# A change to a kernel

A Trainium2 kernel in raw Bass. Each change is traced through the code before it is run; then its result is given, and at the end why.

## The inputs

From the reference program:

~~~python
D_MODEL = 2048
BATCH = 1
SEQ = 256
DEPTH = 1
MIX_WIDTH = D_MODEL
GDN_WIDTH = MIX_WIDTH // 2
GDN_HEAD_DIM = 128
GDN_HEADS = GDN_WIDTH // GDN_HEAD_DIM
GDN_CHUNK = 64
CONV_WIDTH = 4
RG_WIDTH = MIX_WIDTH - GDN_WIDTH
RG_BLOCKS = 8
RG_BLOCK_DIM = RG_WIDTH // RG_BLOCKS
LRU_C = 8.0
N_GROUPS = 4
EXPERTS_PER_GROUP = 8
N_EXPERTS = N_GROUPS * EXPERTS_PER_GROUP
TOP_K = 2
EXPERT_FF = D_MODEL // 4
NORM_EPS = 1e-6
IN_COLS = 4 * GDN_WIDTH + 2 * GDN_HEADS + 2 * RG_WIDTH
kernel_name = "hymba_gdn_rglru_hmoe_block"
~~~

The reference program's inputs, by name, type and shape:

~~~text
x: float32 [1, 256, 2048]
norm_mix_w: float32 [1, 2048]
w_in: float32 [1, 2048, 6160]
gdn_conv_w: float32 [1, 4, 3072]
gdn_a_log: float32 [1, 8]
gdn_dt_bias: float32 [1, 8]
gdn_norm_w: float32 [1, 128]
rg_conv_w: float32 [1, 4, 1024]
rg_conv_b: float32 [1, 1024]
rg_w_rgate: float32 [1, 8, 128, 128]
rg_b_rgate: float32 [1, 1024]
rg_w_igate: float32 [1, 8, 128, 128]
rg_b_igate: float32 [1, 1024]
rg_lambda: float32 [1, 1024]
rg_norm_w: float32 [1, 1024]
w_out: float32 [1, 2048, 2048]
norm_ffn_w: float32 [1, 2048]
router_w_group: float32 [1, 2048, 4]
router_b_group: float32 [1, 4]
router_w_expert: float32 [1, 2048, 32]
router_b_expert: float32 [1, 32]
expert_w1: float32 [1, 32, 2048, 512]
expert_w3: float32 [1, 32, 2048, 512]
expert_w2: float32 [1, 32, 512, 2048]
norm_final_w: float32 [2048]
~~~

## The kernel

This version passes the check below. Parts that the changes do not touch are left out, as marked.

~~~python
from contextlib import ExitStack
import numpy as np
# ... lines 3 to 8 stand in the diff
ACT = mybir.ActivationFunctionType
AX = mybir.AxisListType
P = 128
D = 2048
T = 256
NT = T // P
KD = D // P
NH = 8
HD = 128
CH = 64
NC = T // CH
TAPS = 4
GW = NH * HD
NG = 4
EG = 8
NE = NG * EG
# ... lines 25 to 30 stand in the diff
GELU_C = 0.044715
GELU_S = 0.7978845608028654
HD2 = D // 2
NP = NE // 2
# ... lines 35 to 38 left out
C_TRI = C_LV + LEVELS * P
# ... lines 40 to 42 left out
C_SEL = C_GRP + NE
# ... lines 44 to 74 left out
        self.eng, self.sem, self.base, self.n = eng, sem, 0, 0
# ... lines 76 to 90 left out
def build(nc, ins, out, slots=SLOTS):
    (x, norm_mix_w, w_in, gdn_conv_w, gdn_a_log, gdn_dt_bias, gdn_norm_w, rg_conv_w, rg_conv_b, rg_w_rgate,
     rg_b_rgate, rg_w_igate, rg_b_igate, rg_lambda, rg_norm_w, w_out, norm_ffn_w, router_w_group,
     router_b_group, router_w_expert, router_b_expert, expert_w1, expert_w3, expert_w2, norm_final_w, const) = ins
    with ExitStack() as ctx:
        def sb(name, shape, dt=F32):
            return ctx.enter_context(nc.sbuf_tensor(name, shape, dt))
# ... lines 98 to 103 stand in the diff
        mixT = sb("mixT", [P, KD, T])
        cst = sb("cst", [P, C_END])
        ye = sb("ye", [P, 2, 1024])
        misc = sb("misc", [P, 2688])
        class Region:
            def __init__(self, ap, size):
                self.ap, self.size, self.at = ap, size, 0
            def take(self, *dims):
                n = int(np.prod(dims))
                a = self.ap[:, self.at:self.at + n]
                self.at += n
                assert self.at <= self.size, (self.at, self.size)
                if len(dims) == 1:
# ... lines 117 to 124 stand in the diff
        th = R1.take(3, T)
        nat = R1.take(2, NT, HD)
        rhs = R1.take(2, NT, HD)
# ... lines 128 to 142 stand in the diff
        xc = R2.take(T)
        gg = R2.take(T)
# ... lines 145 to 150 left out
        S = R3.take(HD)
        rgw = R3.take(2, P)
        prm = sb("prm", [P, NQ, NH])
# ... lines 154 to 156 left out
        mixw = sb("mixw", [P, KD])
        ss4 = sb("ss4", [P, 4])
        sd4 = sb("sd4", [P, 4])
        r4 = sb("r4", [P, 4])
        eps_c = sb("eps_c", [P, 2])
# ... lines 162 to 169 stand in the diff
        bar = R0.take(12, T)
        tkn = R0.take(4, NT, 16)
# ... lines 172 to 180 stand in the diff
        wffn = ye[:, :, :].rearrange("p a b -> p (a b)")
        rw = fw[:, 6144:6144 + KD * 36].rearrange("p (k n) -> p k n", k=KD)
        rb = fw[:, 6720:6756]
        R4 = Region(fw[:, 6756:8192], 1436)
        lg = R4.take(NT, 8)
        le = R4.take(NT, NE)
        lm = R4.take(NT, NE)
        oh = R4.take(2, NT, NE)
# ... lines 189 to 192 left out
        slot = R4.take(NT, NE + 2)
        gate = R4.take(NT, NE)
# ... lines 195 to 197 left out
        R5 = Region(mixT[:, :, :].rearrange("p a b -> p (a b)"), 4096)
        y_pair = ye[:, :, :]
        hs = R5.take(FF)
# ... lines 201 to 205 left out
        R6 = Region(hT[:, :, :].rearrange("p a b -> p (a b)"), 4096)
        xT = R6.take(KD, P)
        junk2 = R6.take(D)
        ident = cst[:, C_ID:C_ID + P]
        ones = cst[:, C_ONE:C_ONE + P]
        s_cst = sem("s_cst")
# ... lines 212 to 218 stand in the diff
        s_xss = sem("s_xss")
        s_xh = sem("s_xh")
        s_xT = sem("s_xT")
        s_hT = sem("s_hT")
        s_hTa = sem("s_hTa")
# ... lines 224 to 231 left out
        s_prm = sem("s_prm")
        s_proj = sem("s_proj")
# ... lines 234 to 236 left out
        s_evac = sem("s_evac")
# ... lines 238 to 277 left out
        s_rt = sem("s_rt")
        s_mix = sem("s_mix")
# ... lines 280 to 287 stand in the diff
        s_rw = sem("s_rw")
        s_hss = sem("s_hss")
# ... lines 290 to 323 left out
        w_in_v = w_in[0].rearrange("(k p) n -> p k n", p=P)
        BLOCK_COL = [0, GW, 2 * GW, 3 * GW, 4 * GW + 2 * NH, 5 * GW + 2 * NH]
        x_v = x[0].rearrange("(t p) d -> p t d", p=P)
        w_out_v = w_out[0].rearrange("(k p) n -> p k n", p=P)
# ... lines 328 to 330 left out
        def _(sp):
            sp.dma_start(xn, x_v).then_inc(s_x, 16)
            sp.dma_start(cst[:, :], const).then_inc(s_cst, 16)
            rv = [(vec[0:96, 0, :], gdn_conv_w[0].rearrange("j (b h p) -> (j b h) p", p=P, h=NH)),
# ... lines 335 to 343 left out
                sp.dma_start(to, of).then_inc(s_vec, 16)
            sp.dma_start(wba, w_in_v[:, :, 4 * GW:4 * GW + 2 * NH]).then_inc(s_wba, 16)
# ... lines 346 to 397 stand in the diff
                with sp.Fori(1, NE) as e:
                    for piece in range(6):
                        sp.wait_ge(s_ed, (r * NE + e - 1) * 6 + piece + 1)
                        load_expert(e, piece)
                with sp.If(r + 1 < rounds):
                    for piece in range(6):
                        sp.wait_ge(s_ed, (r * NE + NE - 1) * 6 + piece + 1)
                        load_expert(0, piece)
                sp.nop()
            for t in range(NT):
                sp.wait_ge(s_fin, t + 1)
                sp.dma_start(out_v[:, t], x2[:, t]).then_inc(s_out, 16)
            sp.wait_ge(s_out, 16 * NT)
        @block.tensor
        def _(pe):
            def mm(o, l, r, start, stop):
                return nc.tensor.matmul(o, l, r, start=start, stop=stop, skip_group_check=True)
# ... lines 415 to 420 left out
            for k2 in range(KD // 2):
                if k2 == 0:
                    pe.wait_ge(s_xh, NT)
                if k2 >= 4:
                    pe.wait_ge(s_hT if k2 % 2 == 0 else s_hTa, (k2 - 4) // 2 + 1)
                for k in range(2):
                    for t in range(NT):
                        l = tr(bank[k2 % 4][:, (k * NT + t) * P:(k * NT + t + 1) * P],
                               xn[:, t, (2 * k2 + k) * P:(2 * k2 + k + 1) * P])
                l.then_inc(s_xT, 1)
            pe.wait_ge(s_hT, 4)
            pe.wait_ge(s_hTa, 4)
            pe.wait_ge(s_wba, 16)
# ... lines 434 to 447 stand in the diff
            def heads(h, fill):
                pe.wait_ge(s_rgw, h * 32 + 32)
                pe.wait_ge(s_rx, h + 1)
                mm(bank[5][:, 0:T], rgw[:, 0, :], xc, True, True)
                mm(bank[5][:, T:], rgw[:, 1, :], xc, True, True).then_inc(s_rgmm, 1)
# ... lines 453 to 460 left out
                mm(bank[6][:, :], cst[0:16, C_ONE:C_ONE + P], rsel[:, :, :].rearrange("p a b -> p (a b)"), True, True)\
# ... lines 462 to 475 left out
                pe.wait_ge(s_atm, h * LEVELS + 1)
# ... lines 477 to 480 left out
                for lv in range(1, LEVELS):
                    pe.wait_ge(s_atm, h * LEVELS + lv + 1)
                    pe.wait_ge(s_T, h * LEVELS + lv)
# ... lines 484 to 487 left out
                    pe.wait_ge(s_Pc, h * (LEVELS - 1) + lv)
# ... lines 489 to 493 left out
                pe.wait_ge(s_T, h * LEVELS + LEVELS)
# ... lines 495 to 500 left out
                for c in range(NC):
                    t, lo = c // 2, c % 2 * CH
                    hi = lo + CH
                    l = mm(bank[5][lo:hi, 0:P], tt[lo:hi, t, 1, lo:hi], rhs[lo:hi, 0, t, :], True, c == 0)
                    if c:
                        pe.wait_ge(s_nw, h + 1)
                        pe.wait_ge(s_S, h * 3 + c)
                        l = mm(bank[5][lo:hi, 0:P], nwT[:, c * CH:(c + 1) * CH], S, False, True)
# ... lines 509 to 511 left out
                    if c < NC - 1:
                        mm(bank[4][:, 0:HD], kdec[lo:hi, t, :], vn[lo:hi, t, :], True, True)
                    if c:
                        pe.wait_ge(s_qg, h + 1)
                        mm(bank[7][:, c * CH:(c + 1) * CH], S, qg[:, c * CH:(c + 1) * CH], True, False)
                    mm(bank[7][:, c * CH:(c + 1) * CH], vn[lo:hi, t, :], aa[lo:hi, t, 0, lo:hi], c == 0, True)\
                        .then_inc(s_o, 1)
                    fill(3)
# ... lines 520 to 525 stand in the diff
            for q in range(4):
                for t in range(NT):
# ... lines 528 to 530 left out
            with pe.Fori(1, NH) as i:
                steps = project(i)
                def fill(n):
                    for _ in range(n):
                        next(steps, None)
# ... lines 536 to 566 stand in the diff
                    pe.wait_ge(s_hn, NT)
                    pe.wait_ge(s_x2, 4)
                if k2 >= 4:
                    pe.wait_ge(s_h2T if k2 % 2 == 0 else s_h2Ta, (k2 - 4) // 2 + 1)
                for k in range(2):
                    for t in range(NT):
# ... lines 573 to 579 stand in the diff
                for k in range(KD):
                    l = mm(bank[4][:, t * 64:t * 64 + NG + NE], hT[:, k, t * P:(t + 1) * P], rw[:, k, :],
                           k == 0, k == KD - 1)
            l.then_inc(s_lgt, 1)
            pe.wait_ge(s_oh, 1)
            for t in range(NT):
                for u in range(t + 1):
                    for q in range(2):
                        mm(bank[5][:, t * NE:(t + 1) * NE], cst[:, C_TRI:C_TRI + P] if u == t else ones,
                           oh[:, q, u, :], u == 0 and q == 0, u == t and q == 1)
            for u in range(NT):
                for q in range(2):
                    l = mm(bank[5][:, 2 * NE:3 * NE], ones, oh[:, q, u, :], u == 0 and q == 0, u == 1 and q == 1)
# ... lines 593 to 605 left out
            def combine(m):
# ... lines 607 to 609 left out
                for i in range(8):
# ... lines 611 to 613 left out
                    mm(bank[6 + i % 2][:, :], placeT[:, col // 2, t * P:(t + 1) * P],
                       y_pair[:, col // 2, col % 2 * 512:col % 2 * 512 + 512], True, True).then_inc(s_comb, 1)
            def pair(n, r, p, first):
# ... lines 617 to 619 left out
                for j in range(2):
                    e = pe.snap(n * 2 + j)
                    for half in range(2):
                        for which in range(2):
                            pe.wait_ge(s_ew[half * 2 + which], e * 16 + 16)
                        for k in range(KD // 2):
# ... lines 626 to 632 stand in the diff
                    pe.wait_ge(s_hs, e + 1)
                    for k in range(FC):
                        l = tr(bank[3][:, k * P:(k + 1) * P], hs[:, k * P:(k + 1) * P])
                    l.then_inc(s_HT, 1)
                    if j == 0 and not first:
# ... lines 638 to 646 left out
                        pe.wait_ge(s_yeD, n * 2 + 1)
                    pe.wait_ge(s_g, e + 1)
# ... lines 649 to 655 stand in the diff
                                l = mm(bank[4 + i][side * 64:side * 64 + 64, :], gT[:, k, :],
                                       w2[:, k % 2, col:col + 512], k == 0, k == FC - 1)
                        if k % 2:
                            l.then_inc(s_ed, 1)
            with pe.Fori(0, rounds) as r:
                pair(pe.snap(r * NP), r, 0, True)
                with pe.Fori(1, NP) as p:
# ... lines 663 to 665 left out
        def _(act):
# ... lines 667 to 669 left out
            for t in range(NT):
                link(act.activation(junk, xn[:, t], ACT.Square, accum_out=stat[:, t:t + 1]))
            act.activation(stat[:, 2:4], stat[:, 0:2], ACT.Sqrt, scale=1.0 / D, bias=eps_c[:, 0:1]).then_inc(s_xss, 1)
            act.wait_ge(s_par, 1)
            for k2 in range(1, KD // 2, 2):
                act.wait_ge(s_xT, k2 + 1)
                for k in range(2):
# ... lines 677 to 682 stand in the diff
            act.activation(lamt[:, 1], lamt[:, 0], ACT.Exp, scale=-1.0).then_inc(s_lex, 1)
            act.wait_ge(s_ba, 1)
# ... lines 685 to 690 left out
            def evac(h, b):
                act.wait_ge(s_proj, h * 6 + b + 1)
                src = bank[b % 2][:, 0:T]
# ... lines 694 to 703 stand in the diff
                act.wait_ge(s_sel, h + 1)
                act.activation(lru[:, 0], bank[5][:, 0:T], ACT.Tanh, scale=0.5, bias=ph_bias(0)).then_inc(s_ri, 1)
# ... lines 706 to 728 left out
                for lv in range(1, LEVELS):
                    act.wait_ge(s_P, h * LEVELS + lv + 1)
                    act.activation(pm, bank[3][:, T:].rearrange("p (t i) -> p t i", t=NT), ACT.Copy).then_inc(s_Pc, 1)
                    if lv == 2:
                        tanh_next(0)
                        evac_next(1)
                    if lv == 4:
                        tanh_next(1)
                evac_next(2)
                act.wait_ge(s_w, h + 1)
                act.activation(nwT, bank[6][:, 0:T], ACT.Copy, scale=-1.0).then_inc(s_nw, 1)
                for c in range(NC):
                    lo = c % 2 * CH
                    act.wait_ge(s_v, h * NC + c + 1)
                    act.activation(vn[lo:lo + CH, c // 2, :], bank[5][lo:lo + CH, 0:P], ACT.Copy).then_inc(s_vn, 1)
# ... lines 744 to 749 stand in the diff
                act.activation(sq[:, 0], bank[7][:, 0:T], ACT.Square).then_inc(s_sq, 1)
                act.wait_ge(s_nss, h + 1)
                act.activation(rr, bank[4][:, :].rearrange("p (a b) -> p a b", a=2), ACT.Sqrt,
                               scale=1.0 / HD, bias=eps_c[:, 0:1]).then_inc(s_rt, 1)
                evac_next(4)
                evac_next(5)
# ... lines 756 to 761 left out
            PER = 4
            with act.Fori(1, NH) as i:
# ... lines 764 to 770 stand in the diff
            act.activation(stat[:, 2:4], stat[:, 0:2], ACT.Sqrt, scale=1.0 / D, bias=eps_c[:, 0:1]).then_inc(s_hss, 1)
            for k2 in range(1, KD // 2, 2):
                act.wait_ge(s_h2mm, k2 + 1)
                act.activation(hT[:, 2 * k2:2 * k2 + 2, :], bank[k2 % 4][:, :].rearrange("p (k i) -> p k i", k=2),
                               ACT.Copy).then_inc(s_h2Ta, 1)
            act.wait_ge(s_gex, 1)
            for t in range(NT):
                act.activation(le[:, t, 0:NG], lg[:, t, 0:NG], ACT.Exp, bias=gts[:, t, 0:1],
# ... lines 779 to 783 left out
            with act.Fori(0, rounds) as r:
                with act.Fori(0, NP) as p:
                    n = act.snap(r * NP + p)
                    for q in (1, 3):
                        act.wait_ge(s_xg, n * 4 + q + 1)
                        act.activation(xT[:, q * 4:q * 4 + 4, :], bank[1][:, :].rearrange("p (k i) -> p k i", k=4),
                                       ACT.Copy).then_inc(s_xeA, 1)
                    for j in range(2):
                        e = act.snap(n * 2 + j)
                        act.wait_ge(s_ed, e * 6 + 4)
                        act.activation(hs, bank[2][:, :], ACT.Copy).then_inc(s_hs, 1)
# ... lines 795 to 812 left out
        def _(dve):
# ... lines 814 to 834 left out
            V.tensor_copy(prm[:, 0:Q_BR, :], bank[7][:, 0:Q_BR * NH].rearrange("p (q h) -> p q h", h=NH))
            V.tensor_scalar(prm[:, Q_BR:Q_LAM, :], bank[7][:, Q_BR * NH:Q_LAM * NH].rearrange("p (q h) -> p q h", h=NH),
# ... lines 837 to 841 left out
            for t in range(NT):
                V.tensor_scalar(xn[:, t], xn[:, t], stat[:, 4 + t:5 + t], None, ALU.mult).then_inc(s_xh, 1)
            for k2 in range(0, KD // 2, 2):
                dve.wait_ge(s_xT, k2 + 1)
                for k in range(2):
# ... lines 847 to 852 stand in the diff
            V.tensor_scalar(prm[:, Q_LAM, :], lamt[:, 4], -0.5 * 8.0, None, ALU.mult)
            B = [bar[0:16, i] for i in range(12)]
            dve.wait_ge(s_bath, 1)
            dve.wait_ge(s_alog, 32)
            link(V.tensor_scalar(B[9], B[0], 0.5, 0.5, ALU.mult, ALU.add))
            link(V.tensor_scalar(B[1], bank[4][0:16, 0:T], par16[0:16, 1:2], None, ALU.add))
# ... lines 859 to 864 left out
            link(V.tensor_tensor(B[5], B[4], B[6], ALU.add))
            link(V.tensor_scalar(B[6], B[5], par16[0:16, 3:4], None, ALU.mult))
            link(V.tensor_tensor_scan(B[8], cmask[0:16, :], B[6], 0.0, ALU.mult, ALU.add))
            link(V.tensor_copy(rows[:, 0], B[8]))
            b8 = B[8].rearrange("p (c i) -> p c i", c=NC)
            V.tensor_tensor(B[7].rearrange("p (c i) -> p c i", c=NC), b8[:, :, CH - 1:CH].broadcast_to([16, NC, CH]),
                            b8, ALU.subtract).then_inc(s_barow, 1)
            def conv_taps(h, o, src, q, step):
# ... lines 873 to 886 left out
                i.then_inc(step, 1)
            def params(h):
                link(V.tensor_copy(pc[:, 0:Q_BR], prm[:, 0:Q_BR, h]))
            def conv(h, b):
                dve.wait_ge(s_evac, h * 6 + b + 1)
                conv_taps(h, cq[:, b], th[:, b], b, s_conv)
            def silu(h, b):
                dve.wait_ge(s_th, h * 3 + b + 1)
                V.scalar_tensor_tensor(cq[:, b], th[:, b], 1.0, cq[:, b], ALU.add, ALU.mult).then_inc(s_silu, 1)
            def conv_rx(h):
                dve.wait_ge(s_evac, h * 6 + 5)
                conv_taps(h, xc, xr, "rx", s_rx)
            def silu_z(h):
                V.scalar_tensor_tensor(sz, thz, 1.0, zr, ALU.add, ALU.mult)
            def select(h):
                link(V.tensor_copy(ph[:, :], prm[:, :, h]))
# ... lines 903 to 909 stand in the diff
                for t in range(NT):
                    V.tensor_scalar(gexp[:, t], bank[6][:, t * P:(t + 1) * P], ph[:, Q_GC + t:Q_GC + t + 1], 0.0,
                                    ALU.subtract, ALU.min)
                V.tensor_tensor(bm, bank[6][:, T:].rearrange("p (t i) -> p t i", t=NT),
                                cst[:, C_MS:C_MS + P].rearrange("p (a i) -> p a i", a=1).broadcast_to([P, NT, P]),
                                ALU.mult).then_inc(s_diff, 1)
                dve.wait_ge(s_ri, h * 2 + 2)
                V.tensor_scalar(lru[:, 2], lru[:, 0], 1.0, ph[:, Q_LAM:Q_LAM + 1], ALU.add, ALU.mult).then_inc(s_la, 1)
                dve.wait_ge(s_ss, h + 1)
                link(V.reciprocal(r4[:, :], sd4[:, :]))
                V.tensor_tensor(nat.rearrange("p b t i -> p (b t) i"), bank[2][:, :].rearrange("p (q i) -> p q i", q=4),
                                r4[:, :].rearrange("p (q a) -> p q a", a=1).broadcast_to([P, 4, P]), ALU.mult)\
                    .then_inc(s_nat, 1)
                V.tensor_tensor(rhs[:, 0], bank[3][:, 0:T].rearrange("p (t i) -> p t i", t=NT),
                                ph[:, Q_VB:Q_VB + NT].rearrange("p (q a) -> p q a", a=1).broadcast_to([P, NT, P]),
# ... lines 925 to 928 left out
                V.scalar_tensor_tensor(lru[:, 5], lru[:, 4], 1.0, lru[:, 5], ALU.add, ALU.mult).then_inc(s_m2, 1)
# ... lines 930 to 935 left out
                V.tensor_tensor(aa.rearrange("p t b i -> p (t b i)"), bank[5][:, :],
                                dec.rearrange("p t b i -> p (t b i)"), ALU.mult).then_inc(s_aa, 1)
                pre(0)
                idb = ident.rearrange("p (a i) -> p a i", a=1).broadcast_to([P, NT, P])
                dve.wait_ge(s_atm, h * LEVELS + 1)
                link(V.tensor_tensor(tt[:, :, 1, :], idb, atm[:, 0], ALU.subtract))
                dve.wait_ge(s_P, h * LEVELS + 1)
                V.tensor_tensor(tt[:, :, 0, :], idb, bank[3][:, T:].rearrange("p (t i) -> p t i", t=NT),
                                ALU.subtract).then_inc(s_T, 1)
                link(V.scalar_tensor_tensor(lru[:, 1], lru[:, 1], 1.0, xc, ALU.add, ALU.mult))
                dve.wait_ge(s_mu, h + 1)
# ... lines 947 to 952 stand in the diff
                                    bank[2][:, :], ALU.subtract).then_inc(s_T, 1)
                    if lv == 2:
# ... lines 955 to 960 stand in the diff
                        V.tensor_copy(S, bank[4][:, 0:HD]).then_inc(s_S, 1)
                    else:
                        V.scalar_tensor_tensor(S, S, egb[:, c * CH + CH - 1:c * CH + CH], bank[4][:, 0:HD],
                                               ALU.mult, ALU.add).then_inc(s_S, 1)
                    if c == 0:
# ... lines 966 to 971 stand in the diff
                link(V.reciprocal(rr.rearrange("p a b -> p (a b)"), rr.rearrange("p a b -> p (a b)")))
                V.tensor_tensor(mixT[:, h, :], qg, rr[:, 0], ALU.mult).then_inc(s_mix, 1)
                V.scalar_tensor_tensor(mixT[:, h + NH, :], lru[:, 1], ph[:, Q_RGN:Q_RGN + 1], rr[:, 1],
                                       ALU.mult, ALU.mult).then_inc(s_mix, 1)
# ... lines 976 to 983 stand in the diff
            V.tensor_copy(prm[:, Q_GC:Q_GC + NT, :], tkn[:, 0, :, NH:])
            V.tensor_scalar(prm[:, Q_VB:Q_VB + NT, :], tkn[:, 1, :, 0:NH], 0.5, None, ALU.mult)
            V.tensor_copy(prm[:, Q_KDEC:Q_KDEC + NT, :], tkn[:, 3, :, NH:])
            V.tensor_tensor(prm[:, Q_KB:Q_KB + NT, :], tkn[:, 1, :, 0:NH], tkn[:, 2, :, NH:], ALU.mult)\
                .then_inc(s_prm, 1)
            dve.wait_ge(s_prm, 1)
            select(0)
            with dve.Fori(1, NH) as i:
                link.enter(i - 1, PER_DVE)
                def pre(n):
# ... lines 994 to 996 left out
                    elif n == 1:
                        silu(i, 0)
                        conv(i, 1)
                    elif n == 2:
                        silu(i, 1)
                    elif n == 3:
# ... lines 1003 to 1021 stand in the diff
            link(V.reciprocal(stat[:, 4:6], stat[:, 2:4]))
            for t in range(NT):
                V.scalar_tensor_tensor(hn[:, t], x2[:, t], stat[:, 4 + t:5 + t], wffn, ALU.mult, ALU.mult)\
                    .then_inc(s_hn, 1)
            for k2 in range(0, KD // 2, 2):
                dve.wait_ge(s_h2mm, k2 + 1)
                V.tensor_copy(hT[:, 2 * k2:2 * k2 + 2, :], bank[k2 % 4][:, :].rearrange("p (k i) -> p k i", k=2))\
# ... lines 1029 to 1031 left out
            rbb = rb.rearrange("p (a i) -> p a i", a=1).broadcast_to([P, NT, NG + NE])
            link(V.tensor_tensor(lg[:, :, 0:NG], lgp[:, :, 0:NG], rbb[:, :, 0:NG], ALU.add))
            link(V.tensor_tensor(le, lgp[:, :, NG:NG + NE], rbb[:, :, NG:], ALU.add))
# ... lines 1035 to 1084 left out
            def adds(m):
                for i in range(8):
# ... lines 1087 to 1089 left out
                    V.tensor_tensor(x2c, x2c, bank[6 + i % 2][:, :], ALU.add).then_inc(s_add[t], 1)
            def pair(n, p, first):
# ... lines 1092 to 1096 left out
                for j in range(2):
                    e = dve.snap(n * 2 + j)
                    dve.wait_ge(s_eth, e + 1)
                    V.scalar_tensor_tensor(eth, eth, 1.0, b3[:, :, 0:SLOTS], ALU.add, ALU.mult).then_inc(s_u, 1)
# ... lines 1101 to 1123 left out
            with dve.Fori(0, rounds) as r:
# ... lines 1125 to 1127 left out
                with dve.Fori(1, NP) as p:
                    pair(dve.snap(r * NP + p), p, False)
# ... lines 1130 to 1135 stand in the diff
                V.scalar_tensor_tensor(x2[:, t], x2[:, t], stat[:, 4 + t:5 + t], wfin, ALU.mult, ALU.mult)\
                    .then_inc(s_fin, 1)
        @block.gpsimd
        def _(pool):
            G = nc.gpsimd
            def heads(h):
                pool.wait_ge(s_exp, h * 2 + 2)
                mq = cst[:, C_MQ:C_MQ + P].rearrange("p (a i) -> p a i", a=1).broadcast_to([P, NT, P])
                G.tensor_tensor(dec[:, :, 0, :], gexp, mq, ALU.mult).then_inc(s_dec, 1)
                G.tensor_tensor(dec[:, :, 1, :], gexp, bm, ALU.mult).then_inc(s_dec, 1)
                pool.wait_ge(s_nat, h + 1)
                for o, q in ((rhs[:, 1], Q_KB), (kdec, Q_KDEC)):
                    G.tensor_tensor(o, nat[:, 1], ph[:, q:q + NT].rearrange("p (q a) -> p q a", a=1)
                                    .broadcast_to([P, NT, P]), ALU.mult).then_inc(s_kb, 1)
                pool.wait_ge(s_aa, h + 1)
# ... lines 1151 to 1159 stand in the diff
        "expert_w2", "norm_final_w"]
def kernel(**inputs):
    import numpy as _np
    import concourse.bacc as _bacc
    from concourse import mybir as _mybir
    from concourse.bass_utils import run_bass_kernel_spmd as _run
# ... lines 1166 to 1177 left out
~~~

## The check

Each version is built for the chip and then run in the instruction-level simulator with its race detector on. The run must end, and the outputs must be finite and agree with the reference within bounds. A version can fail by a data race, a semaphore race, a deadlock, NaN or inf, wrong values, a read of memory that it has not written, or a refusal by the build. The simulator fills memory that was never written with NaN and refuses most reads of bytes that still belong to an earlier tile.

## Change 1, to the kernel above

~~~diff
--- before.py
+++ after.py
@@ -3,6 +3,7 @@
 import concourse.bass as bass
 from concourse import mybir
 F32 = mybir.dt.float32
+F32R = mybir.dt.float32r
 I32 = mybir.dt.int32
 U32 = mybir.dt.uint32
 ALU = mybir.AluOpType
@@ -25,6 +26,11 @@
 FF = 512
 FC = FF // P
 SLOTS = 64
+PIECE = 2048
+RING = 3
+SPLIT = 1280
+WOUT = [(n, c) for n in range(4) for c in (0, 2)] + [(n, c) for n in range(4) for c in (1, 3)]
+EW_AT = [5, 2, 3, 4, 0, 1]
 LEVELS = 6
 EPS = 1e-6
 QSCALE = float(HD) ** -0.5
@@ -98,6 +104,9 @@
         def sem(name):
             return ctx.enter_context(nc.semaphore(name))
         bank = [ctx.enter_context(nc.psum_tensor(f"bank{i}", [P, 512], F32)) for i in range(8)]
+        with nc.sbuf_tensor("act_parts", [P, 2, KD, T], F32R) as ap_, nc.sbuf_tensor("w_parts", [P, RING, 2, PIECE],
+                                                                                    F32R) as wp_:
+            parts, wparts = ap_, wp_
         ew = sb("ew", [P, 6, 4096])
         fw = sb("fw", [P, 6 * 2048])
         hT = sb("hT", [P, KD, T])
@@ -117,8 +126,9 @@
                     return a
                 names = "abcd"[:len(dims)]
                 return a.rearrange(f"p ({' '.join(names)}) -> p {' '.join(names)}", **dict(zip(names, dims)))
-        fws = fw[:, :].rearrange("p (s k n) -> p s k n", s=6, k=KD)
-        R1 = Region(ew[:, 4:6, :].rearrange("p a b -> p (a b)"), 8192)
+        raw = fw[:, 0:RING * PIECE].rearrange("p (s n) -> p s n", s=RING)
+        R1 = Region(ew[:, 5, :], 4096)
+        R1b = Region(hT[:, :, :].rearrange("p a b -> p (a b)"), 4096)
         R2 = Region(ye[:, :, :].rearrange("p a b -> p (a b)"), 2048)
         R3 = Region(misc[:, :], 2688)
         cq = R1.take(3, T)
@@ -128,15 +138,15 @@
         kdec = R1.take(NT, HD)
         qkT = R1.take(NT, 2, P)
         dec = R1.take(NT, 2, P)
-        aa = R1.take(NT, 2, P)
-        atm = R1.take(LEVELS, NT, P)
-        tt = R1.take(NT, 2, P)
-        pm = R1.take(NT, P)
-        nwT = R1.take(T)
-        vn = R1.take(NT, HD)
-        qg = R1.take(T)
+        aa = R1b.take(NT, 2, P)
+        atm = R1b.take(LEVELS, NT, P)
+        tt = R1b.take(NT, 2, P)
+        pm = R1b.take(NT, P)
+        nwT = R1b.take(T)
+        vn = R1b.take(NT, HD)
+        qg = R1b.take(T)
         egb = R1.take(T)
-        sq = R1.take(2, T)
+        sq = R1b.take(2, T)
         rr = R2.take(2, T)
         gexp = R2.take(NT, P)
         bm = R2.take(NT, P)
@@ -162,8 +172,8 @@
         stat = sb("stat", [P, 8])
         rows = sb("rows", [16, 2, T])
         rsel = sb("rsel", [16, 2, T])
-        R0 = Region(ew[:, 0:4, :].rearrange("p a b -> p (a b)"), 16384)
-        xn = R0.take(NT, D)
+        xn = mixT[:, :, :].rearrange("p (t k) i -> p t (k i)", t=NT)
+        R0 = Region(fw[:, RING * PIECE:], 6144)
         junk = R0.take(D)
         wba = R0.take(KD, 16)
         vec = R0.take(2, P)
@@ -172,9 +182,6 @@
         lamt = R0.take(6, NH)
         par16 = R0.take(4)
         cmask = R0.take(T)
-        wq_slot = [ew[:, 0:2, :], ew[:, 2:4, :], None, ew[:, 0:2, :]]
-        wq_view = [None if a is None else a.rearrange("p a (k n) -> p (a k) n", n=512) for a in wq_slot]
-        wq_view[2] = fw[:, 0:8192].rearrange("p (k n) -> p k n", n=512)
         x2 = fw[:, 8192:12288].rearrange("p (t d) -> p t d", t=NT)
         hn = fw[:, 0:4096].rearrange("p (t d) -> p t d", t=NT)
         wfin = fw[:, 4096:6144]
@@ -212,7 +219,17 @@
         s_x = sem("s_x")
         s_vec = sem("s_vec")
         s_wba = sem("s_wba")
-        s_win = [sem(f"s_win{b}") for b in range(6)]
+        s_win = [sem(f"s_win{b}") for b in range(RING)]
+        s_high = sem("s_high")
+        s_restD = sem("s_restD")
+        s_restP = sem("s_restP")
+        s_hH = sem("s_hH")
+        s_hL = sem("s_hL")
+        s_mixH = sem("s_mixH")
+        s_mixL = sem("s_mixL")
+        s_mixLP = sem("s_mixLP")
+        s_x2e = sem("s_x2e")
+        s_wfin = sem("s_wfin")
         s_rgw = sem("s_rgw")
         s_init = sem("s_init")
         s_vecT = sem("s_vecT")
@@ -280,8 +297,6 @@
         l_dve = sem("l_dve")
         l_act = sem("l_act")
         l_pool = sem("l_pool")
-        s_wo = [sem(f"s_wo{n}") for n in range(4)]
-        s_wod = sem("s_wod")
         s_x2r = sem("s_x2r")
         s_x2 = sem("s_x2")
         s_wffn = sem("s_wffn")
@@ -346,52 +361,54 @@
             sp.wait_ge(s_init, 1)
             sp.dma_start(par16[8:16, 0:1], gdn_a_log.rearrange("a h -> h a")).then_inc(s_alog, 16)
             sp.dma_start(par16[8:16, 1:2], gdn_dt_bias.rearrange("a h -> h a")).then_inc(s_alog, 16)
+            def slot_free(g):
+                sp.wait_ge(s_restD, g - RING + 1)
+                sp.wait_ge(s_restP, g - RING + 1)
             def load_block(h, b):
-                sp.dma_start(fws[:, b], w_in_v[:, :, bass.ds(h * P + BLOCK_COL[b], P)]).then_inc(s_win[b], 16)
+                sp.dma_start(raw[:, b % RING].rearrange("p (k n) -> p k n", k=KD),
+                             w_in_v[:, :, bass.ds(h * P + BLOCK_COL[b], P)]).then_inc(s_win[b % RING], 16)
             def load_rg(h):
                 sp.dma_start(rgw[:, 0, :], rg_w_rgate[0, h]).then_inc(s_rgw, 16)
                 sp.dma_start(rgw[:, 1, :], rg_w_igate[0, h]).then_inc(s_rgw, 16)
             for b in range(6):
+                if b >= RING:
+                    slot_free(b)
                 load_block(0, b)
             load_rg(0)
             with sp.Fori(1, NH) as h:
                 for b in range(6):
-                    sp.wait_ge(s_proj, (h - 1) * 6 + b + 1)
+                    slot_free(h * 6 + b)
                     load_block(h, b)
                 sp.wait_ge(s_rgmm, h)
                 load_rg(h)
-            for n in range(4):
-                if n == 0:
+            for m, (n, c) in enumerate(WOUT):
+                slot_free(NH * 6 + m)
+                sp.dma_start(raw[:, m % RING].rearrange("p (k n) -> p k n", k=4),
+                             w_out_v[:, c * 4:c * 4 + 4, n * 512:(n + 1) * 512]).then_inc(s_win[m % RING], 16)
+                if m == RING - 1:
                     sp.wait_ge(s_prm, 1)
-                if n == 2:
-                    sp.wait_ge(s_proj, NH * 6)
                     sp.dma_start(x2, x_v).then_inc(s_x2r, 16)
-                if n == 3:
-                    sp.wait_ge(s_wod, 1)
-                sp.dma_start(wq_view[n], w_out_v[:, :, n * 512:(n + 1) * 512]).then_inc(s_wo[n], 16)
-            sp.wait_ge(s_mix, 2 * NH)
-            sp.dma_start(wffn, norm_ffn_w.broadcast_to([P, D])).then_inc(s_wffn, 16)
+                    sp.dma_start(rw[:, :, 0:NG], router_w_group[0].rearrange("(k p) n -> p k n", p=P)).then_inc(s_rw, 16)
+                    sp.dma_start(rw[:, :, NG:], router_w_expert[0].rearrange("(k p) n -> p k n", p=P)).then_inc(s_rw, 16)
+                    sp.dma_start(rb[:, 0:NG], router_b_group.broadcast_to([P, NG])).then_inc(s_rw, 16)
+                    sp.dma_start(rb[:, NG:], router_b_expert.broadcast_to([P, NE])).then_inc(s_rw, 16)
+                if m == 10:
+                    sp.wait_ge(s_mix, 2 * NH)
+                    sp.dma_start(wffn, norm_ffn_w.broadcast_to([P, D])).then_inc(s_wffn, 16)
             def load_expert(e, piece):
                 half, which = piece // 2, piece % 2
                 if piece < 4:
                     src = (expert_w1, expert_w3)[which][0, e].rearrange("(c k p) n -> p c k n", p=P, c=2)[:, half]
-                    dst = ew[:, piece].rearrange("p (k n) -> p k n", n=FF)
+                    dst = ew[:, EW_AT[piece]].rearrange("p (k n) -> p k n", n=FF)
                 else:
                     src = expert_w2[0, e].rearrange("(c k p) n -> p c k n", p=P, c=2)[:, which]
-                    dst = ew[:, piece].rearrange("p (k n) -> p k n", n=D)
+                    dst = ew[:, EW_AT[piece]].rearrange("p (k n) -> p k n", n=D)
                 sp.dma_start(dst, src).then_inc(s_ew[piece], 16)
-            sp.wait_ge(s_wod, 2)
-            for piece in (2, 3, 4, 5):
+            load_expert(0, 0)
+            sp.wait_ge(s_proj, NH * 6 + 16)
+            for piece in range(1, 6):
                 load_expert(0, piece)
-            sp.wait_ge(s_wod, 3)
-            sp.dma_start(wfin, norm_final_w.rearrange("(a d) -> a d", a=1).broadcast_to([P, D])).then_inc(s_rw, 16)
-            sp.dma_start(rw[:, :, 0:NG], router_w_group[0].rearrange("(k p) n -> p k n", p=P)).then_inc(s_rw, 16)
-            sp.dma_start(rw[:, :, NG:], router_w_expert[0].rearrange("(k p) n -> p k n", p=P)).then_inc(s_rw, 16)
-            sp.dma_start(rb[:, 0:NG], router_b_group.broadcast_to([P, NG])).then_inc(s_rw, 16)
-            sp.dma_start(rb[:, NG:], router_b_expert.broadcast_to([P, NE])).then_inc(s_rw, 16)
-            sp.wait_ge(s_wod, 4)
-            for piece in (0, 1):
-                load_expert(0, piece)
+            sp.dma_start(wfin, norm_final_w.rearrange("(a d) -> a d", a=1).broadcast_to([P, D])).then_inc(s_wfin, 16)
             sp.wait_ge(s_nr, 1)
             rounds = sp.value_load(nrounds[0:1, 0:1], min_val=1, max_val=T // CAP)
             with sp.Fori(0, rounds) as r:
@@ -434,14 +451,20 @@
             for k in range(KD):
                 l = mm(bank[4][0:16, 0:T], wba[:, k, :], hT[:, k, :], k == 0, k == KD - 1)
             l.then_inc(s_ba, 1)
+            def wait_piece(g):
+                pe.wait_ge(s_restD, g + 1)
+                pe.wait_ge(s_restP, g + 1)
             def project(h):
                 for b in range(6):
                     o = bank[b % 2][:, 0:T]
-                    pe.wait_ge(s_win[b], h * 16 + 16)
+                    wait_piece(h * 6 + b)
                     if b >= 2 or not isinstance(h, int):
                         pe.wait_ge(s_evac, h * 6 + b - 1)
+                    w = wparts[:, b % RING].rearrange("p a (k n) -> p a k n", k=KD)
                     for k in range(KD):
-                        l = mm(o, fws[:, b, k, :], hT[:, k, :], k == 0, k == KD - 1)
+                        mm(o, w[:, 0, k, :], parts[:, 0, k, :], k == 0, False)
+                        mm(o, w[:, 0, k, :], parts[:, 1, k, :], False, False)
+                        l = mm(o, w[:, 1, k, :], parts[:, 0, k, :], False, k == KD - 1)
                         if k == KD - 1:
                             l.then_inc(s_proj, 1)
                         yield
@@ -520,6 +543,7 @@
                 fill(4)
                 pe.wait_ge(s_sq, h * 2 + 2)
                 mm(bank[4][:, :], ones, sq.rearrange("p a b -> p (a b)"), True, True).then_inc(s_nss, 1)
+            pe.wait_ge(s_hL, 4)
             for _ in project(0):
                 pass
             pe.wait_ge(s_eg, 1)
@@ -536,31 +560,44 @@
                 heads(i - 1, fill)
                 for _ in steps:
                     pass
-            def wo(n, chunks, last):
-                for c in chunks:
+            def wo(m, o, first, last):
+                n, c = WOUT[m]
+                wait_piece(NH * 6 + m)
+                w = wparts[:, m % RING].rearrange("p a (k n) -> p a k n", k=4)
+                for k in range(4):
                     for t in range(NT):
-                        l = mm(bank[2 * n + t][:, :], mixT[:, c, t * P:(t + 1) * P], wq_view[n][:, c, :],
-                               c == 0, c == KD - 1)
-                        if last and c == chunks[-1] and t == NT - 1:
-                            l.then_inc(s_wod, 1)
+                        a = [parts[:, q, c * 4 + k, t * P:(t + 1) * P] for q in range(2)]
+                        mm(o[t][:, :], a[0], w[:, 0, k, :], first and k == 0, False)
+                        mm(o[t][:, :], a[0], w[:, 1, k, :], False, False)
+                        l = mm(o[t][:, :], a[1], w[:, 0, k, :], False, last and k == 3)
+                        if k == 3 and t == NT - 1:
+                            l.then_inc(s_proj, 1)
                         yield
-            pe.wait_ge(s_wo[0], 16)
-            pe.wait_ge(s_mix, 2 * (NH - 1))
-            pe.wait_ge(s_evac, NH * 6)
-            early = [c for c in range(KD) if c % NH != NH - 1]
-            steps = wo(0, early, False)
+            def early():
+                pe.wait_ge(s_evac, NH * 6)
+                for m in range(8):
+                    if m < 2:
+                        pe.wait_ge(s_mixL, m + 1)
+                    elif m % 2 == 0:
+                        pe.wait_ge(s_x2e, m // 2)
+                    yield from wo(m, bank[0:2], m % 2 == 0, m % 2 == 1)
+            steps = early()
+            asked, given = 0, 0
             def fill_w(n):
-                for _ in range(n):
-                    next(steps, None)
+                nonlocal asked, given
+                asked += n
+                while given < min(64, asked * 64 // 79):
+                    next(steps)
+                    given += 1
             heads(NH - 1, fill_w)
             for _ in steps:
                 pass
-            pe.wait_ge(s_mix, 2 * NH)
-            for _ in wo(0, [NH - 1, KD - 1], True):
-                pass
-            for n in range(1, 4):
-                pe.wait_ge(s_wo[n], 16)
-                for _ in wo(n, list(range(KD)), True):
+            pe.wait_ge(s_mixLP, 2)
+            pe.wait_ge(s_mixL, 3)
+            pe.wait_ge(s_x2e, 4)
+            for m in range(8, 16):
+                n = (m - 8) // 2
+                for _ in wo(m, bank[2 * n:2 * n + 2], m % 2 == 0, m % 2 == 1):
                     pass
             for k2 in range(KD // 2):
                 if k2 == 0:
@@ -573,7 +610,7 @@
                         l = tr(bank[k2 % 4][:, (k * NT + t) * P:(k * NT + t + 1) * P],
                                hn[:, t, (2 * k2 + k) * P:(2 * k2 + k + 1) * P])
                 l.then_inc(s_h2mm, 1)
-            pe.wait_ge(s_rw, 16 * 5)
+            pe.wait_ge(s_rw, 16 * 4)
             pe.wait_ge(s_h2T, 4)
             pe.wait_ge(s_h2Ta, 4)
             for t in range(NT):
@@ -626,7 +663,7 @@
                             for which in range(2):
                                 l = mm(bank[2][which * 64:which * 64 + 64, :],
                                        xT[:, half * 8 + k, j * SLOTS:(j + 1) * SLOTS],
-                                       ew[:, half * 2 + which].rearrange("p (k n) -> p k n", n=FF)[:, k, :],
+                                       ew[:, EW_AT[half * 2 + which]].rearrange("p (k n) -> p k n", n=FF)[:, k, :],
                                        half == 0 and k == 0, half == 1 and k == KD // 2 - 1)
                                 if k == KD // 2 - 1:
                                     l.then_inc(s_ed, 1)
@@ -649,7 +686,7 @@
                     for k in range(FC):
                         if k % 2 == 0:
                             pe.wait_ge(s_ew[4 + k // 2], e * 16 + 16)
-                        w2 = ew[:, 4 + k // 2].rearrange("p (k n) -> p k n", n=D)
+                        w2 = ew[:, EW_AT[4 + k // 2]].rearrange("p (k n) -> p k n", n=D)
                         for i in range(2):
                             for side in range(2):
                                 col = (side ^ j) * HD2 + i * 512
@@ -677,6 +714,17 @@
                     l = act.activation(hT[:, 2 * k2 + k, :], bank[k2 % 4][:, k * T:(k + 1) * T], ACT.Copy,
                                        scale=mixw[:, 2 * k2 + k:2 * k2 + k + 1])
                 l.then_inc(s_hTa, 1)
+            for c in range(4):
+                act.wait_ge(s_hT, c + 1)
+                act.wait_ge(s_hTa, c + 1)
+                act.activation(parts[:, 0, c * 4:c * 4 + 4, :], hT[:, c * 4:c * 4 + 4, :], ACT.Copy).then_inc(s_hH, 1)
+            def high(g, slot, use):
+                act.wait_ge(s_win[slot], use * 16)
+                if not (isinstance(g, int) and g < RING):
+                    act.wait_ge(s_proj, g - RING + 1)
+                act.activation(wparts[:, slot, 0, :], raw[:, slot], ACT.Copy).then_inc(s_high, 1)
+            for g in range(RING):
+                high(g, g, 1)
             act.wait_ge(s_alog, 32)
             act.activation(par16[0:16, 2:3], par16[0:16, 0:1], ACT.Exp).then_inc(s_lex, 1)
             act.wait_ge(s_par, 2)
@@ -694,10 +742,13 @@
                 if b == 3:
                     act.activation(thz, src, ACT.Tanh, scale=0.5)
                 act.activation((th[:, 0], th[:, 1], th[:, 2], zr, xr, gg)[b], src, ACT.Copy).then_inc(s_evac, 1)
+                high(h * 6 + b + RING, b % RING, h * 2 + b // RING + 2)
             def tanh_half(h, b):
                 act.wait_ge(s_conv, h * 3 + b + 1)
                 act.activation(th[:, b], cq[:, b], ACT.Tanh, scale=0.5).then_inc(s_th, 1)
-            def heads(h, evac_next, tanh_next):
+            def heads(h, evac_next, tanh_next, mix=None):
+                if mix is not None:
+                    mix()
                 act.wait_ge(s_evac, h * 6 + 6)
                 act.activation(gl2, gg, ACT.Square, scale=GELU_C ** 0.5).then_inc(s_gsq, 1)
                 act.wait_ge(s_rgmm, h + 1)
@@ -744,6 +795,8 @@
                     if c == 1:
                         tanh_next(2)
                         evac_next(3)
+                    if c == 3 and mix is not None:
+                        high_out(8)
                 act.wait_ge(s_y, h + 1)
                 act.activation(sq[:, 1], lru[:, 1], ACT.Square, scale=0.5).then_inc(s_sq, 1)
                 act.wait_ge(s_o, h * NC + NC)
@@ -764,7 +817,24 @@
                 link.enter(i - 1, PER)
                 heads(i - 1, lambda b: evac(i, b), lambda b: tanh_half(i, b))
                 link.leave(NH - 1)
-            heads(NH - 1, lambda b: None, lambda b: None)
+            def high_out(m):
+                high(NH * 6 + m, m % RING, NH * 2 + m // RING + 1)
+            def mix_high():
+                act.wait_ge(s_proj, NH * 6)
+                act.wait_ge(s_mix, 2 * NH - 2)
+                for lo, hi in ((0, 4), (8, 12), (4, 7), (12, 15)):
+                    act.activation(parts[:, 0, lo:hi, :], mixT[:, lo:hi, :], ACT.Copy).then_inc(s_mixH, 1)
+            at = {("e", 0): 3, ("e", 1): 4, ("t", 1): 5, ("e", 2): 6, ("e", 3): 7}
+            def high_at(key):
+                if key in at:
+                    high_out(at[key])
+            heads(NH - 1, lambda b: high_at(("e", b)), lambda b: high_at(("t", b)), mix_high)
+            act.wait_ge(s_mix, 2 * NH)
+            act.activation(parts[:, 0].rearrange("p (a b) t -> p a b t", b=NH)[:, :, NH - 1, :],
+                           mixT[:, :, :].rearrange("p (a b) t -> p a b t", b=NH)[:, :, NH - 1, :], ACT.Copy)\
+                .then_inc(s_mixH, 1)
+            for m in range(9, 16):
+                high_out(m)
             act.wait_ge(s_x2, 4)
             for t in range(NT):
                 link(act.activation(hn[:, t], x2[:, t], ACT.Square, accum_out=stat[:, t:t + 1]))
@@ -847,6 +917,16 @@
                     l = V.tensor_scalar(hT[:, 2 * k2 + k, :], bank[k2 % 4][:, k * T:(k + 1) * T],
                                         mixw[:, 2 * k2 + k:2 * k2 + k + 1], None, ALU.mult)
                 l.then_inc(s_hT, 1)
+            for c in range(4):
+                dve.wait_ge(s_hH, c + 1)
+                V.tensor_tensor(parts[:, 1, c * 4:c * 4 + 4, :], hT[:, c * 4:c * 4 + 4, :],
+                                parts[:, 0, c * 4:c * 4 + 4, :], ALU.subtract).then_inc(s_hL, 1)
+            def rest(g, slot):
+                dve.wait_ge(s_high, g + 1)
+                V.tensor_tensor(wparts[:, slot, 1, 0:SPLIT], raw[:, slot, 0:SPLIT], wparts[:, slot, 0, 0:SPLIT],
+                                ALU.subtract).then_inc(s_restD, 1)
+            for g in range(RING):
+                rest(g, g)
             dve.wait_ge(s_lex, 2)
             log1p(lamt[:, 3], lamt[:, 1], lamt[:, 4], lamt[:, 5], lamt[:, 0])
             link(V.tensor_tensor(lamt[:, 4], lamt[:, 2], lamt[:, 3], ALU.add))
@@ -903,7 +983,7 @@
                 link(V.tensor_scalar(rsel[:, 0], rows[:, 0], cst[0:16, bass.ds(h + (C_SEL + NH), 1)], None, ALU.mult))
                 V.tensor_scalar(rsel[:, 1], rows[:, 1], cst[0:16, bass.ds(h + C_SEL, 1)], None, ALU.mult)\
                     .then_inc(s_sel, 1)
-            def heads(h, pre):
+            def heads(h, pre, between):
                 dve.wait_ge(s_gsq, h + 1)
                 V.scalar_tensor_tensor(gl2, gl2, 1.0, gg, ALU.add, ALU.mult).then_inc(s_gv, 1)
                 dve.wait_ge(s_exp, h * 2 + 1)
@@ -947,6 +1027,7 @@
                 link(V.scalar_tensor_tensor(lru[:, 2], lru[:, 1], 0.5, lru[:, 4], ALU.mult, ALU.mult))
                 link(V.tensor_tensor_scan(lru[:, 0], lru[:, 3], lru[:, 2], 0.0, ALU.mult, ALU.add))
                 V.tensor_tensor(lru[:, 1], lru[:, 0], gg, ALU.mult).then_inc(s_y, 1)
+                between("levels", 0)
                 for lv in range(1, LEVELS):
                     dve.wait_ge(s_U, h * (LEVELS - 1) + lv)
                     V.tensor_tensor(tt.rearrange("p t b i -> p (t b i)"), tt.rearrange("p t b i -> p (t b i)"),
@@ -955,6 +1036,7 @@
                         pre(1)
                     if lv == 4:
                         pre(2)
+                    between("levels", lv)
                 for c in range(NC - 1):
                     dve.wait_ge(s_o, h * NC + c + 1)
                     if c == 0:
@@ -966,6 +1048,7 @@
                         pre(3)
                     if c == 2:
                         pre(4)
+                    between("chunks", c)
                 dve.wait_ge(s_sq, h * 2 + 2)
                 link(V.scalar_tensor_tensor(qg, bank[7][:, 0:T], gnw[:, 0:1], sz, ALU.mult, ALU.mult))
                 dve.wait_ge(s_rt, h + 1)
@@ -976,8 +1059,12 @@
             params(0)
             for b in range(3):
                 conv(0, b)
+                rest(b + 3, b)
                 silu(0, b)
+            rest(6, 0)
             conv_rx(0)
+            rest(7, 1)
+            rest(8, 2)
             silu_z(0)
             dve.wait_ge(s_tokT, 1)
             link(V.tensor_copy(tkn, bank[7][:, 0:P].rearrange("p (q t i) -> p q t i", q=4, t=NT)))
@@ -1003,19 +1090,51 @@
                         conv(i, 2)
                     elif n == 4:
                         silu(i, 2)
-                heads(i - 1, pre)
+                at = {("levels", 0): 3, ("levels", 2): 4, ("levels", 5): 5, ("chunks", 1): 6}
+                def between(what, n):
+                    if (what, n) in at:
+                        rest(i * 6 + at[what, n], at[what, n] % RING)
+                heads(i - 1, pre, between)
                 conv_rx(i)
+                rest(i * 6 + 7, 1)
+                rest(i * 6 + 8, 2)
                 silu_z(i)
                 select(i)
                 link.leave(NH - 1)
-            heads(NH - 1, lambda n: None)
-            dve.wait_ge(s_x2r, 16)
-            for n in range(4):
-                dve.wait_ge(s_wod, n + 1)
+            def rest_out(m):
+                rest(NH * 6 + m, m % RING)
+            def mix_rest(n, view):
+                dve.wait_ge(s_mixH, n)
+                V.tensor_tensor(view(parts[:, 1]), view(mixT[:, :, :]), view(parts[:, 0]), ALU.subtract)\
+                    .then_inc(s_mixL, 1)
+            def add_out(n, o, step):
                 for t in range(NT):
                     l = V.tensor_tensor(x2[:, t, n * 512:(n + 1) * 512], x2[:, t, n * 512:(n + 1) * 512],
-                                        bank[2 * n + t][:, :], ALU.add)
-                l.then_inc(s_x2, 1)
+                                        o[t][:, :], ALU.add)
+                l.then_inc(step, 1)
+            def add_early(n):
+                dve.wait_ge(s_proj, NH * 6 + 2 * n + 2)
+                add_out(n, bank[0:2], s_x2e)
+            def between(what, n):
+                if what == "levels":
+                    {0: lambda: (rest_out(3), add_early(0)), 1: lambda: None, 2: lambda: rest_out(4),
+                     3: lambda: add_early(1), 4: lambda: rest_out(5), 5: lambda: rest_out(6)}[n]()
+                else:
+                    {0: lambda: add_early(2), 1: lambda: rest_out(7), 2: lambda: rest_out(8)}[n]()
+            dve.wait_ge(s_x2r, 16)
+            mix_rest(1, lambda a: a[:, 0:4, :])
+            mix_rest(2, lambda a: a[:, 8:12, :])
+            heads(NH - 1, lambda n: None, between)
+            mix_rest(5, lambda a: a.rearrange("p (a b) t -> p a b t", b=NH)[:, :, NH - 1, :])
+            add_early(3)
+            dve.wait_ge(s_x2e, 4)
+            for m in range(9, 12):
+                rest_out(m)
+            for n in range(4):
+                dve.wait_ge(s_proj, NH * 6 + 8 + 2 * n + 2)
+                add_out(n, bank[2 * n:2 * n + 2], s_x2)
+                for m in range(12 + 2 * n, min(14 + 2 * n, 16)):
+                    rest_out(m)
             link(V.memset(lg, -3.0e38))
             dve.wait_ge(s_hss, 1)
             dve.wait_ge(s_wffn, 16)
@@ -1130,6 +1249,7 @@
                 adds(dve.snap(r * NP + (NP - 1)))
                 link(V.tensor_scalar(slot, slot, -float(CAP), None, ALU.add))
                 link.leave(rounds)
+            dve.wait_ge(s_wfin, 16)
             for t in range(NT):
                 dve.wait_ge(s_frt, t + 1)
                 link(V.reciprocal(stat[:, 4 + t:5 + t], stat[:, 2 + t:3 + t]))
@@ -1151,9 +1271,24 @@
                 for lv in range(LEVELS):
                     m = cst[:, C_LV + lv * P:C_LV + (lv + 1) * P].rearrange("p (a i) -> p a i", a=1)
                     G.tensor_tensor(atm[:, lv], aa[:, :, 1, :], m.broadcast_to([P, NT, P]), ALU.mult).then_inc(s_atm, 1)
+            def rest(g, slot):
+                pool.wait_ge(s_high, g + 1)
+                G.tensor_tensor(wparts[:, slot, 1, SPLIT:], raw[:, slot, SPLIT:], wparts[:, slot, 0, SPLIT:],
+                                ALU.subtract).then_inc(s_restP, 1)
             pool.wait_ge(s_cst, 16)
-            with pool.Fori(0, NH) as h:
-                heads(h)
+            for g in range(9):
+                rest(g, g % RING)
+            with pool.Fori(1, NH) as i:
+                heads(i - 1)
+                for b in range(6):
+                    rest(i * 6 + b + RING, b % RING)
+            heads(NH - 1)
+            for n, lo, hi in ((3, 4, 7), (4, 12, 15)):
+                pool.wait_ge(s_mixH, n)
+                G.tensor_tensor(parts[:, 1, lo:hi, :], mixT[:, lo:hi, :], parts[:, 0, lo:hi, :], ALU.subtract)\
+                    .then_inc(s_mixLP, 1)
+            for m in range(RING, 16):
+                rest(NH * 6 + m, m % RING)
 _INS = ["x", "norm_mix_w", "w_in", "gdn_conv_w", "gdn_a_log", "gdn_dt_bias", "gdn_norm_w", "rg_conv_w", "rg_conv_b",
         "rg_w_rgate", "rg_b_rgate", "rg_w_igate", "rg_b_igate", "rg_lambda", "rg_norm_w", "w_out", "norm_ffn_w",
         "router_w_group", "router_b_group", "router_w_expert", "router_b_expert", "expert_w1", "expert_w3",
~~~

### Trace

1. Hunks in order.
- F32R, PIECE=2048, RING=3, SPLIT=1280, WOUT and EW_AT are added.
- `act_parts` [P,2,16,256] and `w_parts` [P,3,2,2048] are allocated and released just before `ew`.
- `fws` becomes `raw` (fw 0:6144); R1 shrinks to `ew[:,5]`, R1b lies on hT, `xn` on mixT, R0 on fw 6144:12288. The `wq_*` views go.
- Semaphores: `s_win` becomes 3, nine others plus `s_wfin` appear, `s_wo` and `s_wod` go.
- SP: ring loads, w_out in 16 pieces, reordered x2, router, expert and wfin loads.
- PE: three-term products in `project` and `wo`, `early`, paced `fill_w`, banks 0:2 early and 2n:2n+2 late.
- ACT: `high`, `mix_high`, `high_out`. DVE: `rest`, `between`, `mix_rest`, `add_out`. Pool: its share of `rest`, and `mixLP`.

2. Does the aliasing line up? act_parts is 2*16*256*4 = 32 KiB and w_parts is 3*2*2048*4 = 48 KiB. `ew` is 96 KiB in 16 KiB pieces and is the next SBUF tensor. With released space handed out again, parts covers ew 0 and 1, wparts covers ew 2 to 4, and ew 5 is R1. `EW_AT = [5, 2, 3, 4, 0, 1]` fits: piece 0 takes R1, pieces 1 to 3 wparts, 4 and 5 parts. Total SBUF does not grow.

3. Region sums. R1: 768+768+512+512+256+512+512+256 = 4096, exact. R1b: 512+1536+512+256+256+256+256+512 = 4096, exact. R0: 2048+256+256+3072+128+48+4+256 = 6068 of 6144. All asserts hold.

4. Is hT still read when R1b is written? Readers are the `s_ba` matmuls, ACT's `s_hH` copies and DVE's `s_hL` subtractions. The first R1b write is `sq` in ACT `heads(0)`, from bank 2 transposes that PE issues after `s_ba` and after its wait for `s_hL` 4; the `s_hL` work itself waited on `s_hH`. `xn` in mixT is read only before `s_xT`; the first mixT write is at the end of head 0. Closed.

5. Ring indices. `high(h*6+b+RING, b%RING, h*2+b//RING+2)`: g=3 gives slot 0 use 2; g=8 gives slot 2 use 3; h=7, b=5 gives g=50, slot 2, use 17 = 50//3+1. `high_out(0)` would be use 17, and m=15 gives g=63, slot 0, use 22 = 63//3+1. `slot_free(g)` asks for rests g-2, so piece g-3 is finished; its ACT read precedes `s_high`. Could two loads share one `s_win` count? The next load on a slot follows a rest that followed ACT's wait, so no. wparts is overwritten only after `s_proj >= g-2`, piece g-3 consumed; DVE and Pool inherit that through `s_high`.

6. Is every rest done once and in order? DVE: 0-2, 3-5, 6, 7, 8, then i*6+3 to i*6+8, ending at 50; then m=3 to 8 in head 7, 9-11, 12-13, 14-15. Pool: 0-8, i*6+3 to +8, then m=3 to 15. Both total 64. Columns 0:1280 and 1280:2048 cover the piece.

7. Steady loop, i=1. DVE at levels 0 waits high(9), made by evac(1,0). At levels 5 it waits high(11), made by `evac_next(2)` after ACT's levels loop; T for level 5 is already given, so PE moves on. At chunks 1 it waits high(12) from `evac_next(3)`, with S already updated. Load 12 needs rest 9 on both engines; Pool's follows `heads(0)`. SP reaches it past `s_rgmm >= 1`. No cycle.

8. x2 lies on R0. SP loads it after slot_free(50) and `s_prm >= 1`, which follows the last tkn read. Router weights cover fw 6144:6756, old junk, long dead. wffn waits for all `s_mix`, as R2 requires. DVE waits `s_x2r` before head 7; that needs rest 47, done in iteration 7. wfin covers raw slot 2 and is loaded after `s_proj` 64; hn, over raw slots 0 and 1, is written after `s_x2` 4. `s_rw` now has four DMAs and a wait of 64. DVE waits `s_wfin`. Closed.

9. Expert loads. Piece 0 enters R1 after `s_mix` 16; every R1 reader feeds that result. Pieces 1 to 5 wait for `s_proj` 64, the last read of parts and wparts. Both PE views use EW_AT, and the `s_ed` numbering is unchanged.

10. Output projection. m=0..7 use chunks c=0 and 2, covering k 0-3 and 8-11, with mixH/mixL 1 and 2. k 4-6 and 12-14 come from Pool; k 7 and 15 from mixH 5 and mixL 3, after `s_mix` 16. PE waits `s_mixLP` 2, `s_mixL` 3, `s_x2e` 4 before m=8. ACT rewrites parts only after `s_proj` 48. Banks 2 to 7 are free by then, since mixL 3 follows head 7's last bank 7 and bank 4 reads.

11. Banks 0 and 1 early: m=0 waits `s_evac` 48; m=2, 4, 6 wait `s_x2e` 1, 2, 3. `add_early(n)` waits `s_proj` 50, 52, 54, 56, matching two pieces each. Late: `s_proj` 58, 60, 62, 64. Rests 12 and 13 follow add 0, while m=10 and 11 already have theirs. No cycle there.

12. Can `early` block PE inside head 7? With 64/79 pacing, step 48 needs asked 60 and step 49 (wait x2e 3) needs asked 61. DVE does add_early(2) after `s_o` of chunk 0 and before S of chunk 1. So asked must be at most 60 before chunk 0's `s_o` and at least 60 before PE waits S at c=2. With 79 asked in all, final 4, 3 per chunk and x per chunk in the omitted lines, these are 63-3x and 69-2x: x of 1 to 4 suits. Steps 17 and 33 have similar windows (asked 20 and 40) around levels 0 and 3. The deciding fills, in lines 453 to 511, are left out, so this stays open, without printed evidence of a hang.

13. `high_out(8)` at ACT c==3 waits `s_proj` 54, which is step 48, required already by step 12. DVE's rest_out(8) at chunks 2 comes after the S update that c=3 needs. Closed.

14. Operands. Every matmul in the new products pairs F32R with F32R, and every byte is written through an F32R view by ACT, DVE or Pool. Pool touches only SBUF. The DVE subtractions start both inputs at partition 0, so the quadrant hazard of the Trainium skill's VectorE page does not arise. High*high, high*low and low*high leave only a low*low error.

15. Weighing: races, ring counts and regions close. The riskiest new access is the write of `wparts[:, slot]` over a piece PE may still read, closed by `act.wait_ge(s_proj, g - RING + 1)`. The remaining danger is a deadlock in head 7's paced fill, undecided by the printed lines. The forecast is a pass.

Verdict before the run: it passes the check (chance of passing: 76 in 100).

### Result

The version passed the check.

## Why change 1 passed

A near version deadlocked:

~~~text
DeadlockException: Deadlock detected!
simulate(): machine quiescent with 28 timeline(s) still parked — deadlock:
  core 0 I-2337: parked on SemWait { wait: SyncWait { sync_type: semaphore, id: 104, ant_name: Some("s_win0"), wait_mode: sem_ge_imm, wait_value: Some(48), wait_reg: None }, receive_overhead_ns: 4 }
  core 0 I-2877: parked on SemWait { wait: SyncWait { sync_type: semaphore, id: 136, ant_name: Some("s_th"), wait_mode: sem_ge_imm, wait_value: Some(3), wait_reg: None }, receive_overhead_ns: 7 }
[cut]
~~~

From that version to this one:

~~~diff
--- before.py
+++ after.py
@@ -376,10 +376,4 @@
                 load_block(0, b)
             load_rg(0)
-            sp.wait_ge(s_prm, 1)
-            sp.dma_start(x2, x_v).then_inc(s_x2r, 16)
-            sp.dma_start(rw[:, :, 0:NG], router_w_group[0].rearrange("(k p) n -> p k n", p=P)).then_inc(s_rw, 16)
-            sp.dma_start(rw[:, :, NG:], router_w_expert[0].rearrange("(k p) n -> p k n", p=P)).then_inc(s_rw, 16)
-            sp.dma_start(rb[:, 0:NG], router_b_group.broadcast_to([P, NG])).then_inc(s_rw, 16)
-            sp.dma_start(rb[:, NG:], router_b_expert.broadcast_to([P, NE])).then_inc(s_rw, 16)
             with sp.Fori(1, NH) as h:
                 for b in range(6):
@@ -392,4 +386,11 @@
                 sp.dma_start(raw[:, m % RING].rearrange("p (k n) -> p k n", k=4),
                              w_out_v[:, c * 4:c * 4 + 4, n * 512:(n + 1) * 512]).then_inc(s_win[m % RING], 16)
+                if m == RING - 1:
+                    sp.wait_ge(s_prm, 1)
+                    sp.dma_start(x2, x_v).then_inc(s_x2r, 16)
+                    sp.dma_start(rw[:, :, 0:NG], router_w_group[0].rearrange("(k p) n -> p k n", p=P)).then_inc(s_rw, 16)
+                    sp.dma_start(rw[:, :, NG:], router_w_expert[0].rearrange("(k p) n -> p k n", p=P)).then_inc(s_rw, 16)
+                    sp.dma_start(rb[:, 0:NG], router_b_group.broadcast_to([P, NG])).then_inc(s_rw, 16)
+                    sp.dma_start(rb[:, NG:], router_b_expert.broadcast_to([P, NE])).then_inc(s_rw, 16)
                 if m == 10:
                     sp.wait_ge(s_mix, 2 * NH)
~~~

The easiest place to break was SP's order in the lead-in. DVE increments `s_prm` only after head 0's convolutions, `silu(0, 2)` and `rest(6, 0)` to `rest(8, 2)`. Those three rests depend on ring loads 6 to 8, which SP issues in its `Fori(1, NH)`. The near version put `sp.wait_ge(s_prm, 1)` ahead of that loop.

The message fits. For h=0, b=3, `high(h * 6 + b + RING, b % RING, h * 2 + b // RING + 2)` is `high(6, 0, 3)`, a wait for `s_win0` at 48: I-2337, likely ACT. Load 6 stood behind SP's wait. The wait for `s_th` at 3 is `silu(0, 2)`, likely DVE in I-2877. It needs `tanh_half(0, 2)`, apparently behind ACT's parked wait (those lines are left out). Thus DVE could not reach `s_prm`, and SP could not load.

Here the wait stands under `if m == RING - 1:`, after `slot_free(50)`. That needs rest 47, from DVE's iteration i=7, long after `s_prm`, so it cannot hold back a load that `s_prm` needs. The x2 load still precedes DVE's `s_x2r` wait before head 7. The rule is from the code: a wait on an in-order queue must not precede the work that its increment depends on.

On a chip. No chip run of this version is shown, and a pass in the simulator leaves that open.

The trace in hindsight. The forecast was right. Step 8 came nearest: it placed the x2 load after `slot_free(50)` and `s_prm >= 1`, and showed rest 47 finished in iteration 7. It treated `s_prm` as protection of the bytes and did not ask which loads its increment needs; step 7 began its cycle check at i=1, so the lead-in cycle 6 to 8 was not traced.

Step 12 rested on left-out fills and an assumed total of 79; its thresholds recount (48 steps at asked 60, 49 at 61). The pass settles that doubt for the simulator: head 7's pacing does not deadlock there. Step 2 rested on the allocator reusing released space.

To carry over. When a ring-buffered load stream shares an in-order queue with a one-off load, list what the one-off's wait needs, and check that none of it depends on ring loads queued behind that wait, in the lead-in as well as the steady loop.
